# A change to a kernel

A Trainium2 kernel in Tile. Each change is traced through the code before it is run; then its result is given, and at the end why.

## The inputs

From the reference program:

~~~python
D_MODEL = 1024
BATCH = 1
SEQ = 128
DEPTH = 2
DEC_BATCH = 1
DEC_SEQ = 512
PAST_LEN = 128
GRID_W = 64
HEAD_DIM = 64
N_HEADS_A = 16
N_KV_A = 4
WINDOW = 128
BLOCK = 128
N_HEADS_B = 16
WIN_R = 8
WIN_C = 16
D_FF = 2816
CONV_W = 3
ROPE_BASE = 10000.0
EPS = 1e-6
SCALE = HEAD_DIM ** -0.5
N_A = (DEPTH + 1) // 2
N_B = DEPTH // 2
kernel_name = 'hybrid_prefix_diffusion_step'
_drawn_inputs = setup_inputs
def setup_inputs(seed: int = 0) -> dict:
    key = jax.random.key(seed)
    ks = jax.random.split(key, 26)
    f32 = jnp.float32
    def nrm(k, shape, scale):
        return jax.random.normal(k, shape, f32) * scale
    qkv_a = (N_HEADS_A + 2 * N_KV_A) * HEAD_DIM
    qkv_b = 3 * N_HEADS_B * HEAD_DIM
    return {
        'x_prompt': nrm(ks[0], (BATCH, SEQ, D_MODEL), 1.0),
        'x_sample': nrm(ks[1], (DEC_BATCH, DEC_SEQ, D_MODEL), 1.0),
        'cache_k_a': nrm(ks[2], (DEC_BATCH, N_A, PAST_LEN, N_KV_A, HEAD_DIM), 1.0),
        'cache_v_a': nrm(ks[3], (DEC_BATCH, N_A, PAST_LEN, N_KV_A, HEAD_DIM), 1.0),
        'cache_k_b': nrm(ks[4], (DEC_BATCH, N_B, PAST_LEN, N_HEADS_B, HEAD_DIM), 1.0),
        'cache_v_b': nrm(ks[5], (DEC_BATCH, N_B, PAST_LEN, N_HEADS_B, HEAD_DIM), 1.0),
        'c': nrm(ks[6], (DEC_BATCH, D_MODEL), 1.0),
        'c_ctx': nrm(ks[7], (D_MODEL,), 1.0),
        'norm_attn_w': 1.0 + nrm(ks[8], (DEPTH, D_MODEL), 0.05),
        'norm_ffn_w': 1.0 + nrm(ks[9], (DEPTH, D_MODEL), 0.05),
        'w_ada': nrm(ks[10], (DEPTH, D_MODEL, 6 * D_MODEL), D_MODEL ** -0.5),
        'b_ada': nrm(ks[11], (DEPTH, 6 * D_MODEL), 0.02),
        'w_qkv_a': nrm(ks[12], (N_A, D_MODEL, qkv_a), D_MODEL ** -0.5),
        'q_norm_a': 1.0 + nrm(ks[13], (N_A, HEAD_DIM), 0.05),
        'k_norm_a': 1.0 + nrm(ks[14], (N_A, HEAD_DIM), 0.05),
        'sink_a': nrm(ks[15], (N_A, N_HEADS_A), 0.5),
        'w_o_a': nrm(ks[16], (N_A, N_HEADS_A * HEAD_DIM, D_MODEL), (N_HEADS_A * HEAD_DIM) ** -0.5),
        'w_qkv_b': nrm(ks[17], (N_B, D_MODEL, qkv_b), D_MODEL ** -0.5),
        'q_norm_b': 1.0 + nrm(ks[18], (N_B, HEAD_DIM), 0.05),
        'k_norm_b': 1.0 + nrm(ks[19], (N_B, HEAD_DIM), 0.05),
        'rpb_b': nrm(ks[20], (N_B, N_HEADS_B, 2 * WIN_R - 1, 2 * WIN_C - 1), 0.5),
        'w_o_b': nrm(ks[21], (N_B, N_HEADS_B * HEAD_DIM, D_MODEL), (N_HEADS_B * HEAD_DIM) ** -0.5),
        'w_up': nrm(ks[22], (DEPTH, D_MODEL, 2 * D_FF), D_MODEL ** -0.5),
        'conv_w': nrm(ks[23], (DEPTH, CONV_W, 2 * D_FF), 0.5),
        'conv_b': nrm(ks[24], (DEPTH, 2 * D_FF), 0.02),
        'w_down': nrm(ks[25], (DEPTH, D_FF, D_MODEL), D_FF ** -0.5),
    }
def setup_inputs(seed=0):
    import zlib
    import numpy as np
    out = dict(_drawn_inputs(seed))
    spreads = {}
    factors = {'q_norm_a': 8.0, 'sink_a': 64.0, 'q_norm_b': 8.0, 'conv_b': 4.026}
    for name, (base, spread) in spreads.items():
        noise = np.random.default_rng([zlib.crc32(name.encode()), seed]).standard_normal(out[name].shape)
        drawn = base * np.exp(spread * noise) if base else spread * noise
        out[name] = __import__('jax').numpy.asarray(drawn.astype(out[name].dtype))
    for name, factor in factors.items():
        out[name] = (out[name] * factor).astype(out[name].dtype)
    return out
~~~

## The kernel

This version passes the check below. Parts that the changes do not touch are left out, as marked.

~~~python
from contextlib import ExitStack
from itertools import chain
import numpy as np
import concourse.bass as bass
import concourse.tile as tile
from concourse import bass_utils, mybir
from concourse.masks import make_identity
F32 = mybir.dt.float32
F32R = mybir.dt.float32r
AF = mybir.ActivationFunctionType
OP = mybir.AluOpType
AX = mybir.AxisListType
PSUM = bass.MemoryType.PSUM
DRAM = bass.MemoryType.DRAM
P = 128
D = 1024
NS = 512
T = 640
NT = 5
HD = 64
NF = 22
# ... lines 22 to 33 stand in the diff
B_LAG = 18
N_DVE = (3,)
# ... lines 36 to 42 stand in the diff
class Trunk:
# ... lines 44 to 50 stand in the diff
        if space is not None:
            kw["space"] = space
        if space is not DRAM:
            kw["reuse_waits"] = "tile"
# ... lines 55 to 57 left out
    def setup(self):
        nc, I = self.nc, self.I
        cp = self.cp = self.pool(self.top, "const")
        self.sm = self.pool(self.top, "small", bufs=4)
        self.ap = self.pool(self.top, "act", bufs=8)
# ... lines 63 to 70 stand in the diff
        self.identr = cp.tile([P, P], F32R, name="identr")
        nc.vector.tensor_copy(self.identr, self.ident)
        self.normw = cp.tile([P, 2, 2, 8], F32, name="normw")
        nc.sync.dma_start(self.normw, I["normw"])
        self.bcol = cp.tile([P, 2, 48], F32, name="bcol")
        nc.sync.dma_start(self.bcol, I["bcol"])
# ... lines 77 to 86 stand in the diff
        self.act_pin = ld
    def dep(self, ins, on):
        self.tc.add_manual_dep(
            ins.ins, on.ins.name,
            mybir.DependencyInfo(mybir.DependencyClass.NoSync, mybir.DependencyReason.DATA),
            reason="order")
    def dma(self, out, in_):
        i = self.nc.sync.dma_start(out, in_)
        if self.dma_chain:
            self.tc.keep_in_program_order(i)
        return i
    def mm(self, out, lhsT, rhs, start, stop):
        i = self.nc.tensor.matmul(out, lhsT, rhs, start=start, stop=stop)
        if self.chain:
            self.tc.keep_in_program_order(i)
        return i
    def tr(self, out, in_, idn):
        i = self.nc.tensor.transpose(out, in_, idn)
        if self.chain:
            self.tc.keep_in_program_order(i)
        return i
    def load_w(self, src, n, pool, lo_eng=None, stage=None, pin=False):
        nc = self.nc
        size = self.w_size
        if isinstance(pool, tuple):
            hi, lo = pool
        else:
            hi, lo = (pool.tile([P, size], F32R, name=nm, tag=nm, bufs=self.w_bufs)[:, 0:n] for nm in ("whi", "wlo"))
        if isinstance(stage, bass.AP):
            st = stage
        else:
            sp, tag, bufs = stage or (pool, "wst", self.wst_bufs)
            st = sp.tile([P, size], F32, name="wst", tag=tag, bufs=bufs)[:, 0:n]
        self.dma(st, src)
        i = nc.scalar.activation(hi, st, AF.Copy)
        if pin:
# ... lines 123 to 210 stand in the diff
        ss = self.sm.tile([P, 1], F32, name="nss", tag="nss")
        nc.scalar.activation(xn, x, AF.Square, accum_out=ss)
        nc.vector.tensor_scalar(xn, x, self.rsqrt(ss, 1, D), None, op0=OP.mult)
        for h in range(2):
            ps = self.psp.tile([P, 4, P], F32, name="ps_nt", tag="sp"[h], bufs=2)
            for c in range(4):
                self.tr(ps[:, c], xn[:, (4 * h + c) * P:(4 * h + c + 1) * P], self.ident)
            dst = xT[h][:, :, t * P:(t + 1) * P]
            if h == 0:
                nc.scalar.activation(dst, ps, AF.Copy)
            else:
                nc.vector.tensor_copy(dst, ps)
    def first_post(self, xT, hT, h, a, b, lo_eng, pin=False):
        nc = self.nc
        A = self.abA[(0, 0)]
        for lo, hi, j in ((a, min(b, NS), 0), (max(a, NS), b, 1)):
            if lo < hi:
                for c in range(4):
                    f = 4 * h + c
                    v = xT[h][:, c, lo:hi]
                    i = nc.vector.tensor_scalar(v, v, A[:, j, f:f + 1], self.mcol[0][:, j, f:f + 1], op0=OP.mult,
                                                op1=OP.add)
                    if pin:
                        self.tc.keep_in_program_order(i)
        v, d = xT[h][:, :, a:b], [hT[p][h][:, :, a:b] for p in range(2)]
        nc.scalar.activation(d[0], v, AF.Copy)
        lo_eng.tensor_tensor(d[1], v, _f(d[0]), OP.subtract)
    def ada_scale(self, l, s, a=0, b=8):
        if a == 0:
            self.abA[(l, s)] = self.cp.tile([P, 2, 8], F32, name=f"abA{l}{s}")
# ... lines 241 to 245 left out
        g = self.xp.tile([P, 2, D], F32, name=f"gate{l}{s}", tag="gate", bufs=1)
# ... lines 247 to 251 left out
        for _ in self.rsqrt_steps(ss, n, d, out):
# ... lines 253 to 280 left out
        nc.vector.tensor_scalar(xn, x, self.rsqrt(ss, 1, D), None, op0=OP.mult)
# ... lines 282 to 292 left out
    def norm_post(self, ps, xn, l, s, t, hT, perm=False, lo_eng=None):
# ... lines 294 to 296 left out
        A = self.abA[(l, s)]
# ... lines 298 to 314 left out
    def mm3(self, out, lh, ll, rh, rl, first, last):
        mm = self.mm
# ... lines 317 to 319 left out
    def qkv(self, hT, W, t, post, ps=None):
# ... lines 321 to 332 left out
    def load_group(self, name, g, W=None, t=None, pin=False, lo_eng=None):
        which = range(4) if t is None else {0: (0,), 1: (1,), 4: (2, 3)}[t]
# ... lines 335 to 358 left out
    def o_first(self, l, wo, of, xsrc, xdst):
# ... lines 360 to 362 left out
        W = self.load_o(wo, 0)
# ... lines 364 to 379 left out
    def x_update(self, ps, x, t, h, gate, pool_add=True):
# ... lines 381 to 386 left out
    def proj_part(self, hl, W, xs, t, gate):
        hi, lo = hl
        n = len(W)
        sl = slice(t * P, (t + 1) * P)
        for h in range(2):
            ps = self.psp.tile([P, 512], F32, name="ps_dn", tag="dn", bufs=2)
            cs = slice(h * 512, (h + 1) * 512)
            for k in range(n):
                self.mm3(ps, hi[:, k, sl], lo[:, k, sl], W[k][0][:, cs], W[k][1][:, cs], k == 0, k == n - 1)
            self.x_update(ps, xs[t], t, h, gate)
            yield h
    def a_setup(self, pin=False):
        nc, I, mp = self.nc, self.I, self.mp
# ... lines 400 to 410 left out
        wr = mp.tile([P, 2, 2, HD], F32, name="wrowA")
# ... lines 412 to 435 left out
        nc, mp = self.nc, self.mp
        st = {}
# ... lines 438 to 451 left out
        ps = self.psp.tile([P, 512], F32, name="ps_tr", tag="tr", bufs=1)
# ... lines 453 to 456 left out
    def a_place(self, st, t):
# ... lines 458 to 462 left out
        pt = self.psp.tile([P, 512], F32, name="ps_tr", tag="tr", bufs=1)
# ... lines 464 to 470 left out
        nc, mp = self.nc, self.mp
# ... lines 472 to 513 left out
    A_WIN = {0: (0, 3, 384, (0, 1, 5)), 1: (0, 4, 128, (0, 1, 5, 2)), 2: (128, 4, 128, (1, 5, 2, 3)),
             3: (256, 3, 0, (5, 2, 3)), 4: (640, 1, 0, (4,))}
    def a_score(self, st, g, b, sc):
        nc, mp = self.nc, self.mp
        k0, nb, m0, blocks = self.A_WIN[b]
# ... lines 519 to 551 left out
    def a_pv(self, st, g, b, sc, of):
        nc, mp = self.nc, self.mp
        k0, nb, m0, blocks = self.A_WIN[b]
# ... lines 555 to 559 left out
        for i in range(nb + lag):
# ... lines 561 to 565 left out
            if i < nb:
                pp = self.psp.tile([P, 512], F32, name="ps_p", tag="p", bufs=2)
                for h in range(4):
                    self.tr(pp[:, h * P:(h + 1) * P], sc[h][:, i * P:(i + 1) * P], self.ident)
                ph, pl = (x[:, self.ring % 5] for x in self.ptr)
                self.ring += 1
                nc.scalar.activation(ph, pp, AF.Copy)
                nc.vector.tensor_tensor(pl, pp, _f(ph), OP.subtract)
                pts.append((ph, pl))
            if i < nb + lag - 1:
                yield
# ... lines 577 to 579 left out
        nc.scalar.activation(dst, po3[0:64], AF.Copy)
        nc.vector.tensor_tensor(dst, dst, po3[64:128], OP.add)
        yield
    KU_B = {0: (1,), 1: (3,), 2: (5,), 3: (0, 6), 4: (8,), 5: (2, 4, 7)}
    def b_scratch(self, r):
# ... lines 585 to 588 left out
        if r < 8:
            self.dma(self.toep[:, r].rearrange("h (u k) -> h u k", k=8), self.I["rpbp"][:, :, 7 - r:15 - r])
        else:
            qc = r - 8
            self.dma(self.btab[qc * 8:qc * 8 + 8],
                              self.toep.rearrange("h r u -> r h u")[:, :, (15 - qc) * 8:(15 - qc) * 8 + 256])
    def b_setup(self):
        nc, I, mp = self.nc, self.I, self.mp
        self.qTr = self.ap.tile([P, 2, 2, T], F32R, name="qTr", tag="act")
        self.hsb = self.ap.tile([P, NT, 3, P], F32R, name="hsb", tag="act")
        self.ring = 0
        self.maskB = mp.tile([P, 3, 2, P], F32, name="maskB")
        nc.sync.dma_start(self.maskB, I["maskB"])
# ... lines 602 to 610 stand in the diff
        nc, mp, I = self.nc, self.mp, self.I
        st = {"h": [None, None], "n": 0}
        st["y"] = mp.tile([P, NT, 4, HD], F32, name="yb", tag="yb", bufs=2)
        st["v"] = mp.tile([P, 2, 6, P], F32R, name="vb", tag="vb", bufs=self.vb_bufs)
        st["kvc"] = kvc = mp.tile([P, 2, 2, HD], F32, name="kvc", tag="kvc", bufs=1)
        nc.sync.dma_start(kvc[:, 0], I["ckb"][:, 2 * G:2 * G + 2])
        nc.sync.dma_start(kvc[:, 1], I["cvb"][:, 2 * G:2 * G + 2])
        st["kc"] = kc = mp.tile([P, 2, 2, HD], F32R, name="kcb", tag="kcb", bufs=2)
        self.tc.keep_in_program_order(nc.scalar.activation(kc[:, :, 0], kvc[:, 0], AF.Copy))
        nc.gpsimd.tensor_tensor(kc[:, :, 1], kvc[:, 0], _f(kc[:, :, 0]), OP.subtract)
        self.split_v(st["v"][:, :, 5], kvc[:, 1], nc.gpsimd, pin=True)
        return st
    def b_post(self, st, G, t, ps):
# ... lines 624 to 631 stand in the diff
        if t == 4:
            vo = self.sm.tile([P, 2, HD], F32, name="kvo", tag="kvo", bufs=1)
            nc.scalar.activation(vo, ps[:, 256:384].rearrange("p (h d) -> p h d", d=HD), AF.Copy)
        ss = self.sm.tile([P, 8], F32, name="ssa", tag="ssa")
        nc.vector.tensor_reduce(out=ss[:, 0:4], in_=sq.rearrange("p (h d) -> p h d", d=HD), axis=AX.X, op=OP.add)
        r = self.rsqrt(ss[:, 0:4], 4, HD)
        (nc.vector if G < Y_DVE_GROUPS else nc.gpsimd).tensor_tensor(y, y, r[:, :, None].to_broadcast([P, 4, HD]), OP.mult)
# ... lines 639 to 641 left out
    def b_head(self, st, e):
        nc, mp = self.nc, self.mp
# ... lines 644 to 646 left out
        def split(a, b):
            assert st["n"] >= b
            n = b - a
            yq = y[:, a:b, e][:, :, None, :].to_broadcast([P, n, 2, HD])
            yk = y[:, a:b, 2 + e]
            q0, q1 = (hs[:, a:b, i].rearrange("p t (a d) -> p t a d", a=2) for i in range(2))
            nc.scalar.activation(q0, yq, AF.Copy)
            nc.scalar.activation(hs[:, a:b, 2, 0:HD], yk, AF.Copy)
# ... lines 655 to 660 left out
        hd["qT"], hd["kT"], hd["ready"], hd["blocks"] = qT, kT, False, 0
        hd["ph"] = mp.tile([P, 13, P], F32R, name="phb", tag="phb", bufs=self.ptb_bufs)
        hd["pl"] = mp.tile([P, 13, P], F32R, name="plb", tag="plb", bufs=self.ptb_bufs)
        yield
# ... lines 665 to 693 left out
    B_WIN = {0: (0, 0, (0, 1, 2)), 1: (1, 6, (0, 2, 1)), 2: (3, 6, (0, 2, 1)), 3: (5, 3, (0, 1, 2))}
    BV = ((0, 2, 1, 0), (6, 9, 2, 1), (3, 5, 1, 2))
    def b_bias(self, h, w):
# ... lines 697 to 700 left out
        b2 = self.base.rearrange("p (u k) -> p u k", u=2)
        self.nc.gpsimd.tensor_tensor(self.bv[:, a:z:step], self.maskB[:, m], b2, OP.subtract)
    def b_score(self, st, i):
        nc, mp = self.nc, self.mp
        assert st["ready"]
        qT, kT = st["qT"], st["kT"]
        ps = self.psp.tile([P, 512], F32, name="ps_s", tag="s", bufs=2)
        m = self.sm.tile([P, 1], F32, name="bm", tag="bm")
        l = self.sm.tile([P, 1], F32, name="bl", tag="bl")
        if i < 4:
            u0, b0, order = self.B_WIN[i]
            out, n = ps[:, 0:384], 384
            rhs = kT[:, u0:u0 + 3].rearrange("p u k -> p (u k)")
        else:
            out, n, order = ps[:, 0:256], 128, (0,)
# ... lines 716 to 745 left out
        st = sts[G]["h"][e]
# ... lines 747 to 754 left out
        for kb, out, sel in jobs:
# ... lines 756 to 773 left out
    def up(self, hT, W, out):
        ps = self.psp.tile([P, 1024], F32, name="ps_up", tag="up", bufs=3)
        out.append(ps[:, 192:832])
        w = 1024 if len(W) == 1 else 768
        for h in range(2):
            o = ps[:, 192 + h * 320:512 + h * 320]
            sl = slice(h * 320, (h + 1) * 320)
            for c in range(8):
# ... lines 782 to 784 left out
                mm = self.mm
# ... lines 786 to 789 left out
    def conv(self, u, f, pool):
# ... lines 791 to 794 left out
        for a, b in ((0, NS), (NS, T)):
            nc.vector.scalar_tensor_tensor(z[:, a + 1:b], u[:, a:b - 1], w[:, 0:1], z[:, a + 1:b], op0=OP.mult, op1=OP.add)
            nc.vector.scalar_tensor_tensor(z[:, a:b - 1], u[:, a + 1:b], w[:, 2:3], z[:, a:b - 1], op0=OP.mult, op1=OP.add)
        return z
    def ffn(self, l, hT, xs, groups, first, ahead, after):
        nc, fp = self.nc, self.fp
        gate = None
        f = 0
        for gi, n in enumerate(groups):
            gh = self.ap.tile([P, 4, T], F32R, name="gh", tag="act")
            gl = self.ap.tile([P, 4, T], F32R, name="gl", tag="act")
            for k in range(n):
                zz = []
                for ff in (f + k, f + k + NF):
                    if first:
                        u = first.pop(0)
                    else:
                        u = []
                        w = ahead.pop(0) if ahead else self.load_w(self.I["wup"][l, ff], 1024, self.wp)
                        for _ in self.up(hT, [w], u):
                            pass
                    zz.append(self.conv(u[0], ff, fp))
                    after("up")
                silu = nc.scalar.activation(zz[0], zz[0], AF.Silu)
                nc.vector.tensor_tensor(zz[0], zz[0], zz[1], OP.mult)
                nc.scalar.activation(gh[:, k], zz[0], AF.Copy)
                nc.gpsimd.tensor_tensor(gl[:, k], zz[0], _f(gh[:, k]), OP.subtract)
            last = gi == len(groups) - 1
            if last:
                self.pin_exp(silu)
            W = [self.load_w(self.I["wdown"][l, f + k], 1024, self.wp) for k in range(n)]
            f += n
            if gate is None:
                gate = self.load_gate(l, 1)
            if last:
# ... lines 830 to 840 stand in the diff
        k.setup()
        adactx = top.enter_context(ExitStack())
        k.adp = k.pool(adactx, "ada")
        xin = [I["x"][t * P:(t + 1) * P] for t in range(NT)]
        c2 = top.enter_context(ExitStack())
        k.wst_bufs, k.w_bufs, k.w_size = 2, 6, 768
# ... lines 847 to 853 stand in the diff
            sp = k.pool(c1, "start", side="right")
# ... lines 855 to 874 stand in the diff
                    k.first_post(xT, hT, 0, i * P, i * P + P, nc.gpsimd, pin=True)
                else:
# ... lines 877 to 883 stand in the diff
            k.mp = k.pool(c2, "mixa", side="right")
            k.qT_bufs, k.pexp_bufs = 3, 4
            k.a_setup(pin=True)
# ... lines 887 to 893 stand in the diff
            for n in range(21):
                g, t = n // 5, n % 5
                u = n - 4
                if t == 0 and 0 < g < 4:
                    sts.append(k.a_begin(g))
                if n == 19:
                    k.dma_chain = False
                if n in (4, 14):
                    ofs.append(k.ap.tile([P, 4, T], F32, name="of", tag="act"))
                gens = {"T": place, "S": iter(()), "V": iter(()), "Q": iter(()), "A": steps}
                if 0 <= u + 1 < 20:
                    scs[u + 1] = []
                    gens["S"] = k.a_score(sts[(u + 1) // 5], (u + 1) // 5, (u + 1) % 5, scs[u + 1])
                if u >= 0:
                    gens["V"] = k.a_pv(sts[u // 5], u // 5, u % 5, scs[u], ofs[u // 10])
                if g < 4:
                    place = iter(())
# ... lines 911 to 917 stand in the diff
                    gens["S"] = chain(gens["S"], *(k.a_score(st, 3, v - 15, scs[v]) for v in (18, 19)))
                    gens["V"] = chain(gens["V"], *(k.a_pv(st, 3, v - 15, scs[v], ofs[1]) for v in (17, 18, 19)))
                    gens["O"] = k.o_first(0, "woa", ofs[0], xin, k.xd[0])
                    run(gens, SLOTS["AT"])
# ... lines 922 to 924 left out
                if g < 3 and t in (0, 1, 4):
                    Wn = k.load_group("wqa", g + 1, Wn if t else None, t)
                if t == 4 and g < 3:
                    W = Wn
            k.chain = False
            for _ in steps:
                pass
# ... lines 932 to 935 left out
def mixer_b(nc, k, tc, top, hT, W):
        I = k.I
        with ExitStack() as c2:
            k.wst_bufs, k.w_bufs, k.w_size = 2, 6, 768
            cw = top.enter_context(ExitStack())
            k.wp = k.pool(cw, "wb")
            k.mp = k.pool(c2, "mixb", side="right")
            k.vb_bufs, k.ptb_bufs, k.peb_bufs = 3, 2, 3
            for i in range(len(W), 4):
                W.append(k.load_w(I["wqb"][0, i], 768, k.wp, nc.vector if LO_DVE_SLOTS else None))
# ... lines 946 to 948 left out
            if k.q_next is not None:
                k.st_next = k.b_begin(0)
                sts.append(k.st_next)
                for _ in k.q_next:
# ... lines 953 to 959 stand in the diff
            outs = iter(())
            scs = {}
            def score(u):
# ... lines 963 to 966 left out
                yield
            def pt(u):
                k.b_pt(sts[u // 10]["h"][u // 5 % 2], u % 5, *scs.pop(u))
                yield
            for s in range(41):
                G, t = s // 5, s % 5
                if t == 0 and len(sts) <= G < 8:
                    sts.append(k.b_begin(G))
# ... lines 975 to 977 left out
                if s in (9, 29):
                    ofs.append(k.ap.tile([P, 4, T], F32, name="of", tag="act"))
                base = 2 * s - B_LAG
                gens = {"H": heads, "Q": iter(())}
                gens["S"] = chain(*(score(u) for u in (base + 2, base + 3) if 0 <= u < 80))
                gens["P"] = chain(*(pt(u) for u in (base, base + 1) if 0 <= u < 80))
# ... lines 984 to 986 left out
                gens["V"] = outs
                if G < 8:
                    st = sts[G]
                    if s != 4 or k.q_next is None:
                        ps = k.psp.tile([P, 512], F32, name="ps_mm", tag=Q_TAGS[s], bufs=2) if s in Q_TAGS else None
                        gens["Q"] = k.qkv(hT, W, t, lambda ps: k.b_post(st, G, t, ps), ps)
                    run(gens, SLOTS[f"b{t}"] if s != 4 else "H", only="HV")
                else:
                    for n in (12, 13, 14, 15):
                        outs = chain(outs, k.b_out(n, sts, ofs[1]))
                    gens["S"] = chain(*(score(u) for u in range(base + 2, 80)))
                    gens["P"] = chain(*(pt(u) for u in range(base, 80)))
                    gens["V"] = outs
                    gens["O"] = k.o_first(1, "wob", ofs[0], k.xd[1], k.xd[2])
                    run(gens, SLOTS["BT"])
                if G < 7 and t in (0, 1, 4):
                    Wn = k.load_group("wqb", G + 1, Wn if t else None, t, s < W_PIN_SLOTS, nc.vector if s < LO_DVE_SLOTS else None)
                if t == 4:
                    W = Wn
            k.chain = False
        finish_layer(k, 1, "wob", ofs[1], k.xd[2], cw)
def run(gens, order, only=""):
    for c in order:
        next(gens[c], None)
    for c, g in gens.items():
# ... lines 1012 to 1020 stand in the diff
        k.xp = k.pool(c, f"x{l}", side="right")
        k.fp = k.pool(c, f"ffn{l}", side="right")
        if l == 1:
# ... lines 1024 to 1030 stand in the diff
            dv = pm.rearrange("p (h c r) -> p h c r", h=8, r=2)
            sv = k.ident.rearrange("p (r h c) -> p h c r", r=2, h=8)
            nc.vector.tensor_copy(dv[:, 0:7], sv[:, 1:8])
            nc.vector.tensor_copy(dv[:, 7], sv[:, 0])
        xs = []
        for t in range(NT):
            x = k.xp.tile([P, D], F32, name="x", tag="x", bufs=5)
            nc.sync.dma_start(x, xsrc[t])
            xs.append(x)
# ... lines 1040 to 1045 stand in the diff
        k.xn_bufs = 3
        xns = {}
        def norm(t, where):
            xn = xns.pop(t)
            k.norm_post(k.norm_tr(xn, t, dn=where == "d"), xn, l, 1, t, hT)
        def product(t, h):
            ps = k.psp.tile([P, 512], F32, name="ps_dn", tag="dn", bufs=2)
            for _ in k.o_product(ps, hl, W[h], t):
                pass
            k.x_update(ps, xs[t], t, h, k.gateo, pool_add=False)
            if h == 1:
                xns[t] = k.norm_stat(xs[t], k.fp)
# ... lines 1058 to 1060 left out
        for c_ in OPROJ.split():
# ... lines 1062 to 1064 left out
            elif c_[0] == "w":
                src = k.I["wup"][l, (0, NF, 1)[i]]
                stage = ust[:, 768 * i:768 * i + 768], (ust[:, 2304:2560] if i == 0 else None)
                ups.append(k.up(hT, [k.load_w(src[:, a:b], b - a, k.wp, None, s)
                                     for a, b, s in ((0, 768, stage[0]), (768, 1024, stage[1]))], first[i]))
            elif c_[0] == "u":
                next(ups[i])
            else:
                product(int(c_[0]), i)
        for u in ups:
            for _ in u:
                pass
        ust = k.ap.tile([P, 4 * T], F32, name="ust", tag="act")
        ahead = []
        for i in range(2):
            wx = k.ap.tile([P, 4 * T], F32R, name="wx", tag="act")
            ahead.append(k.load_w(k.I["wup"][l, (NF + 1, 2)[i]], 1024, (wx[:, 0:1024], wx[:, 1024:2048]), None,
                                  ust[:, 1024 * i:1024 * i + 1024]))
        cw.close()
        k.wst_bufs, k.w_bufs, k.w_size = 2, 5, 1024
# ... lines 1085 to 1099 stand in the diff
            for _ in steps:
                pass
            if l == 0:
                k.ada_scale(1, 0)
                k.ada_scale(1, 1)
                k.hT_next = k.new_hT("hB")
                wx = [k.ap.tile([P, 4 * T], F32R, name="wxb", tag="act") for _ in range(2)]
                at = [w[:, i * 768:(i + 1) * 768] for w in wx for i in range(3)]
                k.W_next = [k.load_w(k.I["wqb"][0, i], 768, tuple(at[2 * i:2 * i + 2]), None,
                                     k.adp.tile([P, 1024], F32, name="wxs", tag="adst", bufs=4)[:, 0:768])
# ... lines 1110 to 1112 left out
            def part(t, h, ks):
                sl, cs = slice(t * P, (t + 1) * P), slice(h * 512, (h + 1) * 512)
                for i in ks:
                    k.mm3(bank[t, h], g[0][:, i, sl], g[1][:, i, sl], W[i][0][:, cs], W[i][1][:, cs], i == 0, i == 3)
            def done(t, h):
                k.x_update(bank.pop((t, h)), xs[t], t, h, gate, pool_add=False)
                if l == 1:
                    sl = slice(h * 512, (h + 1) * 512)
                    o = k.O["out_1_dram"][0, t * P:(t + 1) * P, sl] if t < 4 else k.O["out_0_dram"][0, :, sl]
                    nc.sync.dma_start(o, xs[t][:, sl])
                elif h == 1:
                    nc.sync.dma_start(k.xd[1][t], xs[t])
                    xns[t] = k.norm_stat(xs[t], k.fp)
            def norm_b(t):
                xn = xns.pop(t)
                k.norm_post(k.norm_tr(xn, t, True), xn, 1, 0, t, k.hT_next, True, nc.vector if t in N_DVE else None)
            def q_next(n):
                if k.q_next is None:
                    k.q_next = k.qkv(k.hT_next, k.W_next, 4, lambda ps: k.b_post(k.st_next, 0, 4, ps),
                                     k.psp.tile([P, 512], F32, name="ps_mm", tag="dn", bufs=2))
                for _ in range(n):
                    next(k.q_next)
            up = k.psp.tile([P, 2, 512], F32, name="ps_dn", tag="up", bufs=3)
            for w in LAST.split():
                if w[0] in "nq":
                    if l == 0:
                        (norm_b if w[0] == "n" else q_next)(int(w[1]))
                    continue
                t, h = int(w[0]), int(w[1])
                if (t, h) not in bank:
                    bank[t, h] = up[:, h] if t == 4 else k.psp.tile([P, 512], F32, name="ps_dn", tag="dn", bufs=2)
                part(t, h, {"a": range(3), "b": (3,), "": range(4)}[w[2:]])
                if w[2:] != "a":
                    done(t, h)
            k.chain = False
# ... lines 1148 to 1156 stand in the diff
    f = np.float32
# ... lines 1158 to 1163 stand in the diff
    o["wada"] = a["w_ada"].reshape(2, 4, 2, P, 12, 512).transpose(0, 4, 1, 3, 2, 5)
    w = a["w_qkv_a"][0]
    w = np.concatenate([w[:, :1024].reshape(D, 4, 256), w[:, 1024:1280].reshape(D, 4, 64),
                        w[:, 1280:].reshape(D, 4, 64)], -1)
    o["wqa"] = w.reshape(4, 2, P, 4, 384).transpose(3, 0, 2, 1, 4).reshape(4, 4, P, 768)
    w = a["w_qkv_b"][0].reshape(D, 3, 8, 128).transpose(0, 2, 1, 3).reshape(D, 8, 384)
    o["wqb"] = w.reshape(4, 2, P, 8, 384).transpose(3, 0, 2, 1, 4).reshape(8, 4, P, 768)
    wo = a["w_o_a"][0].reshape(2, 2, 4, HD, D).transpose(0, 2, 1, 3, 4), a["w_o_b"][0]
    for n, w in zip(("woa", "wob"), wo):
        o[n] = w.reshape(2, 4, P, 2, 512).transpose(0, 3, 2, 1, 4).reshape(2, 2, P, 2048)
    o["wup"] = a["w_up"].reshape(2, 8, P, 44, P).transpose(0, 3, 2, 1, 4).reshape(2, 44, P, D)
    o["wdown"] = a["w_down"].reshape(2, NF, P, D)
    o["conv"] = np.concatenate([a["conv_w"], a["conv_b"][:, None]], 1).reshape(2, 4, 44, P).transpose(0, 3, 2, 1)
    sw = np.arange(HD).reshape(2, 2, 16)[:, ::-1].reshape(HD)
    o["wrowA"] = np.stack([np.stack([v, v[sw]]) for v in (a["q_norm_a"][0], a["k_norm_a"][0])])
    o["wrowB"] = np.stack([a["q_norm_b"][0], a["k_norm_b"][0]])
# ... lines 1180 to 1184 left out
    o["rpbp"] = np.pad(a["rpb_b"][0].transpose(0, 2, 1), ((0, 0), (8, 8), (0, 0)))
    t = np.arange(NS)
    fr = (f(10000.0) ** (-np.arange(16, dtype=f) / f(16))).astype(f)
    ar, ac = ((pos.astype(f)[:, None] * fr).astype(f) for pos in (t // 64, t % 64))
    cos = np.concatenate([np.cos(ar), np.cos(ar), np.cos(ac), np.cos(ac)], 1)
    sin = np.concatenate([-np.sin(ar), np.sin(ar), -np.sin(ac), np.sin(ac)], 1)
    o["rope"] = np.stack([cos, sin]).astype(f).reshape(2, 4, P, HD).transpose(2, 0, 1, 3)
    q, kk = np.arange(P)[:, None], np.arange(P)[None, :]
    z = np.zeros((P, P), f)
    pv = np.where(kk >= q, f(0), f(-NEG))
    nx = np.where(kk <= q, f(0), f(-NEG))
    o["maskA"] = np.concatenate([z, pv, z, z, nx, z], 1)
    qc = (np.arange(P) // 8)[:, None]
    kc = (np.arange(256) // 8)[None, :] - 8
# ... lines 1199 to 1205 left out
def kernel(**inputs):
    import concourse.bacc as _bacc
    nc = _bacc.Bacc("TRN2", target_bir_lowering=False, num_devices=1)
    arrays, I, O = {}, {}, {}
    for name, a in layout(inputs).items():
        arrays[f"in_{name}_dram"] = a
        I[name] = nc.dram_tensor(f"in_{name}_dram", a.shape, mybir.dt.from_np(a.dtype), kind="ExternalInput").ap()
    for i, shape in enumerate(_OUTS):
        n = f"out_{i}_dram"
        O[n] = nc.dram_tensor(n, shape, F32, kind="ExternalOutput").ap()
# ... lines 1216 to 1219 left out
~~~

## The check

Each version is built for the chip and then run in the instruction-level simulator with its race detector on. The run must end, and the outputs must be finite and agree with the reference within bounds. A version can fail by a data race, a semaphore race, a deadlock, NaN or inf, wrong values, a read of memory that it has not written, or a refusal by the build. The simulator fills memory that was never written with NaN and refuses most reads of bytes that still belong to an earlier tile. Tile gives a tile its slot at its first write; tiles of one tag take their slots in the order in which the code first writes them, while other ready work may be reordered; a deadlock over slots is found when the kernel is built. The race detector takes semaphore waits and drains, with what follows from them, as order. Queue order serves between TensorE's matmuls and transposes, except in the row-tile case below; on another engine it does not order a compute instruction's write after an earlier compute instruction's read, whatever the distance. It also counts as data races, when nothing orders them, two engines on one PSUM bank and 32-partition quadrant, reads included; two matmuls from different row tiles of one tiling mode into one bank and quadrant; and two Pool instructions in which different Q7 cores both read or both write the same 16 partitions, the cores being counted from each operand's start partition. A wait on an engine's compute instruction covers its earlier compute instructions. Most reads of SBUF or PSUM bytes last written under another tensor's name are refused, padding included.

## Change 1, to the kernel above

~~~diff
--- before.py
+++ after.py
@@ -22,12 +22,15 @@
 EPS = 1e-6
 NEG = -1.0e30
 TU = 47
-SLOTS = {"A0": "QQQQQQQQATT", "A1": "QQAQAQQAQQTQT", "A2": "QQAQAQQAQQTQT", "A3": "QSQASQQQSQQQTTSAA", "AT": "SSVOOVVSVOSOOTVVOOSOVSTVVOSVSOOOVVSOVSOVVSSOVOOVOVOOOV",
-       "a0": "VSQQSQVVSASVVTQQVTQQQQ", "a1": "QSSVVQQAVSVSQQQQVTQVQT", "a2": "SQVQQSVSAVSQQVVTQQQTVQ",
-       "a3": "QQVSSQQAVVVSVVSQQQQTTQ", "a4": "SSQQQVVSSVQQQAVVQTVQTQ",
-       "b0": "SVQQSQHPPVQQQQVQ", "b1": "VQHPSQQSHPQQVQQHV", "b2": "QHVQSPSQHQVQVQHPQ",
-       "b3": "HHSQVSQHPQQQVQVHQP", "b4": "SHPQQVSVQQHQQVQPH", "BT": "OSPOPSSVOOSOPVVSSOHHPOHPVOOHPOPOHVOOHOOPHSOSVHHSVVPOHOSVHPSHPOOHPOHSSOPVSVSPOVSPOOOVPPOOPVVVOOV"}
-START = "p p x0 p x1 d p n0 x2 n1 p p x3 d n2 p p x4 n3 p n4 s f0 p d w0 p w1 f1 f4 q d f2 f3 p w2 w3 d p"
+SLOTS = {"A0": "QQQQQQQQTT", "A1": "QQQQQQQTQT", "A2": "QQQQQQQTQT", "A3": "QSQSQQQSQQQTTS",
+         "AT": "SSVOOVVSVOSOOTVVOOSOVSTVVOSVSOOOVVSOVSOVVSSOVOOVOVOOOV",
+         "a0": "VSQQSQVVSSVVTQQVTQQQQ", "a1": "QSSVVQQVSVSQQQQVTQVQT", "a2": "SQVQQSVSVSQQVVTQQQTVQ",
+         "a3": "QQVSSQQVVVSVVSQQQQTTQ", "a4": "SSQQQVVSSVQQQVVQTVQTQ",
+         "b0": "SVQQSQHPPVQQQQVQ", "b1": "VQHPSQQSHPQQVQQHV", "b2": "QHVQSPSQHQVQVQHPQ",
+         "b3": "HHSQVSQHPQQQVQVHQP", "b4": "SHPQQVSVQQHQQVQPH",
+         "BT": "OSPOPSSVOOSOPVVSSOHHPOHPVOOHPOPOHVOOHOOPHSOSVHHSVVPOHOSVHPSHPOOHPOHSSOPVSVSPOVSPOOOVPPOOPVVVOOV"}
+ADA_SLOTS, ADA_PLACES = (1, 3, 5, 8, 11, 14), (4, 10)
+START = "p p x0 p p x1 p p n0 x2 n1 p p x3 n2 p x4 n3 n4 p s f0 w0 w1 p p f1 f4 p f2 f3 q p w2 w3 p p"
 LO_DVE_SLOTS = 2
 Y_DVE_GROUPS = 1
 Q_TAGS = {1: "p", 3: "p"}
@@ -36,7 +39,7 @@
 W_PIN_SLOTS = 1
 O_DVE = (), (0, 2)
 LAST = "40a 41a 00a 01a 40b 41b 00b 01b 10 11 n4 20 n0 21 30 n1 31 n2 q6 n3"
-ADA_STEPS = [1, 1, 1, 2, 1, 1, 1, 1]
+ADA_UPS = (0, 1, 3, 4, 6, 7, 8, 9, 11, 12, 14, 15, 17, 18, 20, 21, 23, 24, 26, 27, 29, 30, 32, 33), (0, 1, 3, 4)
 OPROJ = "00 10 20 01 11 21 n0 30 n1 40 w0 n2 31 41 w1 u0 n3d w2 u1 n4d u2 u0 u1 u2"
 def _f(ap):
     return ap.bitcast(F32)
@@ -44,7 +47,7 @@
     def __init__(self, nc, tc, I, O, ctx):
         self.nc, self.tc, self.I, self.O = nc, tc, I, O
         self.top = ctx
-        self.act_pin = self.q_next = None
+        self.act_pin = self.q_next = self.ada_next = None
         self.chain = self.dma_chain = False
     def pool(self, ctx, name, bufs=1, space=None, side=None):
         kw = dict(name=name, bufs=bufs)
@@ -63,8 +66,9 @@
         self.dp = self.pool(self.top, "dram", space=DRAM)
         craw = cp.tile([P, 8, 2], F32, name="craw")
         nc.sync.dma_start(craw, I["c2"])
-        self.cT = cp.tile([P, 8, 2], F32, name="cT")
-        silu = nc.scalar.activation(self.cT, craw, AF.Silu)
+        self.cT = cp.tile([P, 8, 32], F32, name="cT")
+        nc.vector.memset(self.cT, 0.0)
+        silu = nc.scalar.activation(self.cT[:, :, 0:2], craw, AF.Silu)
         self.pin_exp(silu)
         self.ident = cp.tile([P, P], F32, name="ident")
         make_identity(nc, self.ident)
@@ -77,10 +81,8 @@
         self.mcol = [cp.tile([P, 2, 48], F32, name=f"mcol{l}") for l in range(2)]
         self.abA = {}
         self.gd = self.dp.tile([2, 2, 2, D], F32, name="gd")
-        self.e01 = e = cp.tile([P, 2, 2], F32, name="e01")
-        nc.vector.memset(e, 0.0)
-        for j in range(2):
-            nc.vector.memset(e[:, j, j:j + 1], 1.0)
+        self.sel = cp.tile([P, 2], F32, name="sel")
+        nc.sync.dma_start(self.sel, I["sel"])
     def pin_exp(self, after):
         ld = self.nc.scalar.preload_act_table_set("natural_log_exp_and_others")
         self.dep(ld, after)
@@ -123,88 +125,63 @@
             self.tc.keep_in_program_order(i)
         (lo_eng or nc.gpsimd).tensor_tensor(lo, st, _f(hi), OP.subtract)
         return hi, lo
-    def ada_dve(self, l, n):
-        nc, ad = self.nc, self.adp
-        acc = ad.tile([P, 2, 512], F32, name="adacc", tag="adst", bufs=4)
-        for i in range(4):
-            st = self.ada_tile(ad, l, n, i)
-            for k in range(2):
-                kc = 2 * i + k
-                for j in range(2):
-                    col = self.cT[:, kc, j:j + 1]
-                    if kc == 0:
-                        ins = nc.vector.tensor_scalar(acc[:, j], st[:, k], col, None, op0=OP.mult)
-                    else:
-                        ins = nc.vector.scalar_tensor_tensor(acc[:, j], st[:, k], col, acc[:, j], op0=OP.mult, op1=OP.add)
-                    self.tc.keep_in_program_order(ins)
-            yield
-        ps = self.ps1("ps_ada")
-        if (n // 2) % 3 == 2:
-            for j in range(2):
-                self.mm(ps[0:2], self.e01[:, j], acc[:, j], start=(j == 0), stop=(j == 1))
-            row = ad.tile([2, 512], F32, name="adrow", tag="adrow", bufs=1)
-            nc.vector.tensor_copy(row, ps[0:2])
-            self.ada_done(l, n, row)
-        else:
-            for m in range(4):
-                for j in range(2):
-                    self.mm(ps[:, 2 * m + j:2 * m + j + 1], acc[:, j, m * P:(m + 1) * P], self.e01[:, 0, 0:1], True, True)
-            self.ada_cols(l, n, ps)
+    def ada_tiles(self, l, n):
+        return [self.ada_tile(self.adp, l, n, i) for i in range(4)]
     def ada_tile(self, pool, l, n, i, tag="adst", bufs=4):
         st = pool.tile([P, 2, 512], F32, name="adst", tag=tag, bufs=bufs)
         self.dma(st, self.I["wada"][l, n, i])
         return st
-    def ada_ahead(self, l, blocks, ahead):
-        q = []
-        for n in blocks:
+    def ada_sums(self, ps, tiles, which):
+        for q in range(2):
+            for i in which:
+                self.mm(ps[32 * i:32 * i + 32], self.cT[:, 2 * i + q], tiles[i][:, q], start=(q == 0), stop=(q == 1))
+    def ada_row(self, l, n, ps, on_act):
+        row = self.adp.tile([P, 512], F32, name="adrow", tag="adrow", bufs=1)
+        if (n // 2) % 3 == 2:
+            self.dma(row[98:99], self.I["b_ada"][l, n * 512:n * 512 + 512].partition_broadcast(1))
+        if on_act:
+            self.nc.scalar.activation(row[0:98], ps[0:98], AF.Copy)
+        else:
+            self.nc.vector.tensor_copy(row[0:98], ps[0:98])
+        return row
+    def ada_queue(self, blocks, on_act, tag, bufs):
+        tiles = self.ada_next or self.ada_tiles(*blocks[0])
+        self.ada_next = None
+        for i, (l, n) in enumerate(blocks):
+            ps = self.psp.tile([P, 512], F32, name="ps_ada", tag=tag, bufs=bufs)
+            self.ada_sums(ps, tiles, range(4))
+            row = self.ada_row(l, n, ps, on_act)
+            if i + 1 < len(blocks):
+                tiles = self.ada_tiles(*blocks[i + 1])
+            yield
+            self.ada_done(l, n, row, ps)
+            yield
+    def ada_first(self, pool, order):
+        for n, tag in order:
+            ps = self.psp.tile([P, 512], F32, name="ps_row", tag=tag, bufs=2 if tag == "mm" else 1)
+            tiles = []
             for i in range(4):
-                q.append(self.ada_tile(self.adp, l, n, i))
-                if len(q) > ahead:
-                    yield q.pop(0)
-        yield from q
-    def ada_pe(self, l, n):
-        nc, ad = self.nc, self.adp
-        row = ad.tile([2, 512], F32, name="adrow", tag="adrow", bufs=1)
-        for i in range(4):
-            w = next(self.ada_in)
-            ps = self.ps1("ps_ada")
-            for q in range(2):
-                self.mm(ps[0:2], self.cT[:, 2 * i + q], w[:, q], start=(q == 0), stop=(q == 1))
-            if i == 0:
-                nc.vector.tensor_copy(row, ps[0:2])
-            else:
-                nc.vector.tensor_tensor(row, ps[0:2], row, OP.add)
-            yield
-        self.ada_done(l, n, row)
-        yield
-    def ada_done(self, l, n, row):
+                tiles.append(self.ada_tile(pool, 0, n, i, "load", 12))
+                if i % 2:
+                    self.ada_sums(ps, tiles, (i - 1, i))
+                if i == 3:
+                    row = self.ada_row(0, n, ps, True)
+                yield
+            self.ada_done(0, n, row, ps)
+    def ada_done(self, l, n, row, ps):
         nc = self.nc
         if (n // 2) % 3 == 2:
-            br = self.adp.tile([2, 512], F32, name="brow", tag="brow", bufs=1)
-            nc.sync.dma_start(br, self.I["b_ada"][l, n * 512:n * 512 + 512].partition_broadcast(2))
-            nc.vector.tensor_tensor(br, row, br, OP.add)
-            nc.sync.dma_start(self.gd[l, n // 6, :, (n % 2) * 512:(n % 2) * 512 + 512], br)
+            self.mm(ps[0:2], self.sel[0:99], row[0:99], True, True)
+            nc.vector.tensor_copy(row[0:2], ps[0:2])
+            self.dma(self.gd[l, n // 6, :, (n % 2) * 512:(n % 2) * 512 + 512], row[0:2])
         else:
-            pt = self.ps1("ps_ada")
             for m in range(4):
-                self.tr(pt[:, 2 * m:2 * m + 2], row[:, m * P:(m + 1) * P], self.ident[0:2, 0:2])
-            self.ada_cols(l, n, pt)
+                self.mm(ps[:, 2 * m:2 * m + 2], row[0:98, m * P:(m + 1) * P], self.sel[0:98], True, True)
+            self.ada_cols(l, n, ps)
     def ada_cols(self, l, n, ps):
         self.nc.vector.tensor_tensor(self.mcol[l][:, :, 4 * n:4 * n + 4],
                                      ps[:, 0:8].rearrange("p (m j) -> p j m", j=2),
                                      self.bcol[:, l, 4 * n:4 * n + 4][:, None, :].to_broadcast([P, 2, 4]), OP.add)
-    def ada_first(self, pool, order):
-        for n in order:
-            ps = self.psp.tile([P, 512], F32, name="ps_row", tag="mm", bufs=2)
-            for i in range(4):
-                w = self.ada_tile(pool, 0, n, i, "load", 13)
-                for q in range(2):
-                    self.mm(ps[0:2], self.cT[:, 2 * i + q], w[:, q], start=(i == 0 and q == 0), stop=(i == 3 and q == 1))
-                if i == 3:
-                    row = self.adp.tile([2, 512], F32, name="adrow", tag="adrow", bufs=1)
-                    self.nc.vector.tensor_copy(row, ps[0:2])
-                yield
-            self.ada_done(0, n, row)
     def first_pre(self, x, t, xT, pool):
         nc = self.nc
         xn = pool.tile([P, D], F32, name="xn", tag="xn", bufs=2)
@@ -602,9 +579,7 @@
         wr = mp.tile([P, 2, HD], F32, name="wrowB")
         nc.sync.dma_start(wr, I["wrowB"].partition_broadcast(P))
         nc.vector.tensor_scalar(wr[:, 0], wr[:, 0], -HD ** -0.5, None, op0=OP.mult)
-        self.wB = mp.tile([P, 2, 2, HD], F32, name="wB")
-        for i in range(2):
-            nc.vector.tensor_copy(self.wB[:, i], wr[:, i][:, None, :].to_broadcast([P, 2, HD]))
+        self.wB = wr
         self.bv = mp.tile([P, 9, P], F32, name="bv")
         nc.gpsimd.memset(self.bv, 0.0)
     def b_begin(self, G):
@@ -624,8 +599,9 @@
         nc, mp = self.nc, self.mp
         st["n"] += 1
         y = st["y"][:, t]
-        nc.vector.tensor_tensor(y, ps[:, 0:256].rearrange("p (h d) -> p h d", d=HD),
-                                self.wB.rearrange("p a b d -> p (a b) d"), OP.mult)
+        nc.vector.tensor_tensor(y.rearrange("p (a b) d -> p a b d", a=2),
+                                ps[:, 0:256].rearrange("p (a b d) -> p a b d", a=2, d=HD),
+                                self.wB[:, :, None, :].to_broadcast([P, 2, 2, HD]), OP.mult)
         sq = ps[:, 0:256]
         nc.scalar.activation(sq, sq, AF.Square)
         self.split_v(st["v"][:, :, t], ps[:, 256:384].rearrange("p (h d) -> p h d", d=HD))
@@ -830,11 +806,8 @@
                 after("last", (gh, gl), W, gate)
                 continue
             for t in range(NT):
-                for h in self.proj_part((gh, gl), W, xs, t, gate):
-                    if t == 2 and h == 0:
-                        after("up")
-    def ps1(self, name):
-        return self.psp.tile([P, 512], F32, name=name, tag=self.tag1, bufs=self.tag1_bufs)
+                for _ in self.proj_part((gh, gl), W, xs, t, gate):
+                    pass
 def body(nc, tc, I, O):
     with ExitStack() as top:
         k = Trunk(nc, tc, I, O, top)
@@ -847,7 +820,6 @@
         cw = top.enter_context(ExitStack())
         k.wp = k.pool(cw, "wa")
         k.psp = k.pool(c2, "psa", space=PSUM)
-        k.tag1, k.tag1_bufs = "tr", 1
         k.chain = k.dma_chain = True
         hT = k.new_hT("hA")
         with ExitStack() as c1:
@@ -855,20 +827,18 @@
             xT = [k.ap.tile([P, 4, T], F32, name=f"xT{h}", tag="act") for h in range(2)]
             xt, W, sts = [], [], []
             q0 = k.qkv(hT, W, 0, lambda ps: k.a_post(sts[0], 0, 0, ps))
-            rows, sums = k.ada_first(sp, (0, 2, 1)), k.ada_dve(0, 3)
+            rows = k.ada_first(sp, ((0, "mm"), (2, "mm"), (1, "o"), (3, "tr")))
             for w in START.split():
                 i = int(w[1:] or 0)
                 if w[0] == "p":
                     next(rows, None)
-                elif w[0] == "d":
-                    next(sums, None)
                 elif w[0] == "x":
-                    xt.append(sp.tile([P, D], F32, name="x0", tag="load", bufs=13))
+                    xt.append(sp.tile([P, D], F32, name="x0", tag="load", bufs=12))
                     k.dma(xt[-1], xin[i])
                 elif w[0] == "n":
                     k.first_pre(xt[i], i, xT, sp)
                 elif w[0] == "w":
-                    W.append(k.load_w(I["wqa"][0, i], 768, k.wp, None, (sp, "load", 13)))
+                    W.append(k.load_w(I["wqa"][0, i], 768, k.wp, None, (sp, "load", 12)))
                 elif w[0] == "s":
                     k.ada_scale(0, 0, 0, 4)
                 elif w[0] == "f":
@@ -877,7 +847,7 @@
                     for _ in range(4):
                         next(q0)
             k.ada_scale(0, 0, 4, 8)
-            k.ada_in = k.ada_ahead(0, range(4, 10), 2)
+            k.ada_next = k.ada_tiles(0, 4)
             k.first_post(xT, hT, 1, 0, P, nc.vector)
             k.first_post(xT, hT, 1, P, 2 * P, nc.gpsimd, pin=True)
         with c2:
@@ -887,7 +857,7 @@
             k.first_post(xT, hT, 1, 2 * P, NS, nc.gpsimd, pin=True)
             k.first_post(xT, hT, 1, NS, T, nc.gpsimd, pin=True)
             sts.append(k.a_begin(0))
-            steps = ada_queue(k, 0, range(4, 10), k.ada_pe)
+            steps = k.ada_queue([(0, n) for n in range(4, 10)], True, "mm", 2)
             ofs, scs = [], {}
             k.xd = [k.dp.tile([NT, P, D], F32, name=f"xd{i}") for i in range(3)]
             place = iter(())
@@ -911,7 +881,11 @@
                     st = sts[g]
                     gens["Q"] = k.qkv(hT, W, t, lambda ps: k.a_post(st, g, t, ps)) if n else q0
                     place = k.a_place(st, t)
-                    run(gens, SLOTS[f"A{n}" if n < 4 else f"a{t}"])
+                    order = SLOTS[f"A{n}" if n < 4 else f"a{t}"]
+                    if n in ADA_SLOTS:
+                        a, b = ADA_PLACES
+                        order = order[:a] + "A" + order[a:b] + "A" + order[b:]
+                    run(gens, order)
                 else:
                     for v in (18, 19):
                         scs[v] = []
@@ -953,7 +927,6 @@
                     pass
                 k.psf.close()
             k.psp = k.pool(c2, "psb", space=PSUM)
-            k.tag1, k.tag1_bufs = "tr", 1
             for w in range(3):
                 k.b_bias(0, w)
             heads = iter(())
@@ -1012,9 +985,6 @@
         if c not in only and c != "A":
             for _ in g:
                 pass
-def ada_queue(k, l, blocks, how):
-    for n in blocks:
-        yield from how(l, n)
 def finish_layer(k, l, wo, of, xsrc, cw):
     nc = k.nc
     with ExitStack() as c:
@@ -1024,7 +994,6 @@
             k.adp = k.pool(c, "ada2", side="right")
         k.psf = ExitStack()
         k.psp = k.pool(k.psf, f"psf{l}", space=PSUM)
-        k.tag1, k.tag1_bufs = "dn", 2
         k.z_bufs = 4
         if l == 0:
             pm = k.perm = k.cp.tile([P, P], F32, name="perm")
@@ -1040,6 +1009,7 @@
         hl = k.split_oT(of, l == 0)
         W = k.load_o(wo, 1)
         hT = k.new_hT(f"hF{l}")
+        k.ada_next = k.ada_tiles(l, 10)
         k.convc = k.fp.tile([P, 44, 4], F32, name="convc")
         nc.sync.dma_start(k.convc, k.I["conv"][l])
         k.chain = True
@@ -1085,15 +1055,13 @@
         k.wp = k.pool(c, f"wf{l}")
         first = list(first)
         k.chain = False
-        if l == 0:
-            steps = ada_queue_l0(k)
-        else:
-            steps = ada_queue(k, 1, range(10, 12), k.ada_dve)
-        SK = list(ADA_STEPS)
+        blocks = [(l, 10), (l, 11)] + [(1, n) for n in range(10) if l == 0]
+        steps = k.ada_queue(blocks, False, "dn", 2)
+        ups_done = iter(range(44))
         def after(kind, *args):
             if kind == "up":
-                for _ in range(SK.pop(0) if SK else 1):
-                    next(steps, None)
+                if next(ups_done) in ADA_UPS[l]:
+                    next(steps)
             else:
                 last(*args)
         def last(g, W, gate):
@@ -1148,9 +1116,6 @@
         k.ffn(l, hT, xs, (4, 4, 2, 4, 4, 4), first, ahead, after)
         if l == 1:
             k.psf.close()
-def ada_queue_l0(k):
-    yield from ada_queue(k, 0, range(10, 12), k.ada_dve)
-    yield from ada_queue(k, 1, range(0, 10), k.ada_dve)
 _OUTS = [(1, 128, 1024), (1, 512, 1024), (1, 1, 128, 4, 64), (1, 1, 128, 4, 64), (1, 1, 128, 16, 64), (1, 1, 128, 16, 64)]
 def layout(i):
     a = {k: np.asarray(v) for k, v in i.items()}
@@ -1158,6 +1123,7 @@
     o = {}
     o["x"] = np.concatenate([a["x_sample"][0], a["x_prompt"][0]], 0)
     o["c2"] = np.stack([a["c"][0], a["c_ctx"]], -1).reshape(8, P, 2).transpose(1, 0, 2)
+    o["sel"] = np.stack([(np.arange(P) % 32 == j) | (np.arange(P) == 98) for j in range(2)], 1)
     o["normw"] = np.stack([a["norm_attn_w"], a["norm_ffn_w"]], 1).reshape(2, 2, 8, P).transpose(3, 0, 1, 2)
     o["bcol"] = a["b_ada"].reshape(2, 48, P).transpose(2, 0, 1)
     o["b_ada"] = a["b_ada"]
~~~

### Trace

1. Hunks in order.
   - SLOTS loses its "A" letters, and START is rewritten. ADA_SLOTS, ADA_PLACES and ADA_UPS are new.
   - `cT` grows to [P,8,32]. `e01` goes and `sel` [P,2] arrives by DMA.
   - The ada code is replaced: `ada_sums` writes four PSUM quadrants, `ada_row` copies 98 partitions, and `ada_done` folds them through `sel`.
   - `wB` becomes [P,2,HD] with a broadcast read.
   - `ffn` loses its `after("up")` in the projection, and `ps1` goes.
   - `ada_first` covers blocks 0,2,1,3 on tags mm, mm, o, tr. Tag "load" goes from 13 to 12 slots.
   - `ada_next` preloads, `ada_queue` becomes a method, and `layout` adds `sel`.

2. Is `ada_sums` legal? `self.mm(ps[32 * i:32 * i + 32], self.cT[:, 2 * i + q], tiles[i][:, q], ...)` has K=128, M=32, N=512 fp32, which is one bank. Output starts are 0, 32, 64 and 96, all allowed column tiles. The Trainium skill's PSUM page says a first matmul clears the bits of only the quadrants it writes. So the q=0 start of i=1 leaves the group of i=0 open, and q=1 accumulates properly. All four use row tile 0, so no pair comes from different row tiles. Columns 2..31 of `cT` come from `nc.vector.memset(self.cT, 0.0)`, so partitions 2..31 of each quadrant hold zeros.

3. Does the fold add the right rows? `sel` is 1 where p%32 == j, or p == 98. Within 0..97 this takes 0,32,64,96 for j=0 and 1,33,65,97 for j=1. Row 98 carries the bias from `self.dma(row[98:99], ...)`, and only gate blocks read `row[0:99]`. The other blocks read `row[0:98]`, filled by the copy from `ps[0:98]`. Each output [128,2] at columns 2m..2m+1 is overwritten with start True and nothing accumulates, so clearing the bank's bits harms nothing. These matmuls overwrite the sums only after the copy has read them, because they need `row`. The fold closes correctly.

4. `sel` is built as a boolean array while its tile is F32. The tail of `layout` (lines 1199 to 1205) is left out, so a final conversion cannot be read, and nothing is concluded from it.

5. Row slot: `adrow` has one buffer. In `ada_queue` each block's `ada_done` is traced before the next block's `ada_row`, so the new row's first write waits only for earlier matmuls and the earlier gate DMA. The next block's weight DMAs stand before that gate DMA in the chain, but they need only `adst` slots, which the finished sums release. No cycle appears.

6. "load" with 12 slots: the 13th tile reuses the slot of the first weight tile, whose sums are issued at the second p. The x tiles are released by `n0` to `n4`, and each n stands soon after its x. No holder waits for a later loader that needs its slot.

7. Now the generator counts. In `ada_queue` each block yields twice. Blocks 4..9 give 12 yields, and six ADA_SLOTS with two "A" each give 12. Layer 0's FFN has 12 blocks, so 24 yields, and `ADA_UPS[0]` has 24 entries. Layer 1 has 2 blocks, 4 yields and 4 entries. The bare `next(steps)` never runs out, and each `ada_done` precedes its second yield. These counts agree.

8. `ada_first`: each block yields four times, and `self.ada_done(0, n, row, ps)` stands after the fourth yield, so it runs on the following `next`. Four blocks give 16 yields, and the last `ada_done` needs a 17th call. Counting p in START: "p p" 2, after x0 4, after x1 6, after n1 8, after n2 9, after n4 10, after w1 12, after f4 13, after q 14, after w3 16. The string ends there.

9. By hand: calls 1-4 are block 0. Call 5 runs done(0), and calls 5-8 are block 2. Call 9 runs done(2), and calls 9-12 are block 1. Call 13 runs done(1), and calls 13-16 are block 3. Call 16 makes block 3's last sums in "tr" and its row, and yields. done(3) would be call 17. The old string had 13 p for 12 yields, plus five d for the old block-3 sums, so both old generators did finish.

10. Is `rows` resumed elsewhere? After the loop come `k.ada_scale(0, 0, 4, 8)`, `k.ada_next = k.ada_tiles(0, 4)` and two `first_post` calls. Nothing there advances `rows`. The later queue is `[(0, n) for n in range(4, 10)]`, so block 3 is not made again. Thus `mcol[0][:, :, 12:16]` is never written by `ada_cols(0, 3, ps)`, its only visible writer.

11. Who reads those columns? Columns 0..7 are the shift that `first_post` adds through `self.mcol[0][:, j, f:f + 1]`, so columns 8..15 are the scale. Part of `ada_scale`'s body is left out, but its range 4..8 for (l,s)=(0,0) selects scale features 4..7, which are columns 12..15. The early `s` covers 0..4 and comes after done(2), at call 9, so it is safe. The later call takes four unwritten columns into `abA[(0,0)]`, and `first_post` with h=1 multiplies `xT[1]` by them.

12. What do those bytes hold? `mcol` is in the constant pool, allocated from the start and partly written, so no earlier tile owned them in the printed code. Memory never written is filled with NaN. The scale becomes NaN and spreads into `xT[1]`, `hT` and every qkv product.

13. Remaining places. The `wB` broadcast gives q,q,k,k in the order (a b), as before. It keeps one PSUM input and one SBUF input, with three free dims. The copy of `ps[0:2]` into `row[0:2]` waits for the matmul reading `row`. `ada_next` for layer l is loaded before the FFN uses it, and block (l,10) matches `blocks[0]`.

14. Weighing: the missing 17th advance is certain on every schedule. It leaves four scale columns unwritten, and the simulator's fill makes them NaN at the first use. It could also be labelled a read of unwritten memory, but the fill shows itself as NaN. The boolean `sel` is only an unseen possibility. The forecast is NaN on the way, from `ada_scale(0, 0, 4, 8)`.

Verdict before the run: it produces NaN or inf (chance of passing: 4 in 100).

### Result

The version read memory that it had not written, or went out of bounds.

~~~text
RuntimeError: Attempt to read data for sbuf tensor mcol0_83 (id: 12) accessed memory that's uninitialized
~~~

## Trying a fix

Steps 8 to 11 found it: `START` holds 16 p where `rows` needs 17, so `mcol[0][:, :, 12:16]` stays unwritten. The message's `mcol0_83` is that tile, read by `ada_scale(0, 0, 4, 8)`. The rewritten `START` must supply the missing advance.

~~~diff
--- before.py
+++ after.py
@@ -31,5 +31,5 @@
          "BT": "OSPOPSSVOOSOPVVSSOHHPOHPVOOHPOPOHVOOHOOPHSOSVHHSVVPOHOSVHPSHPOOHPOHSSOPVSVSPOVSPOOOVPPOOPVVVOOV"}
 ADA_SLOTS, ADA_PLACES = (1, 3, 5, 8, 11, 14), (4, 10)
-START = "p p x0 p p x1 p p n0 x2 n1 p p x3 n2 p x4 n3 n4 p s f0 w0 w1 p p f1 f4 p f2 f3 q p w2 w3 p p"
+START = "p p x0 p p x1 p p n0 x2 n1 p p x3 n2 p x4 n3 n4 p s f0 w0 w1 p p f1 f4 p f2 f3 q p w2 w3 p p p"
 LO_DVE_SLOTS = 2
 Y_DVE_GROUPS = 1
~~~

The 17th p runs `ada_done(0, 3, row, ps)` before `ada_scale(0, 0, 4, 8)`, so columns 12 to 15 are written first. It adds no load and no tile; the "tr" bank and the single `adrow` slot are held only until its four matmuls and `ada_cols` end, before block 4 or `a_place` need them. The other yield counts agree. What remains is a later fault that the early stop hid, such as a race or a slot cycle. Chance of passing: 82 in 100.

The patched version passed the check.

The run confirms that the 17th advance ends the refused read and that nothing it hid fails the check; the patched version was not run on a chip. The patch cures the fault and gives up no part of the change. That `ada_scale(0, 0, 4, 8)` makes the read rests on a partly left-out body, so it is only likely. No other printed place needs mending: the later yield counts agree.

## Why change 1 failed

The deciding rule is the check's: most reads of SBUF bytes that the version has not written are refused at the read, this one included. Before the change block 3 came from `ada_dve(0, 3)`, which yields four times; the fifth "d" of the old `START` ran its `ada_cols`.

By the code, a chip would be harmed too: scale features 4 to 7 would come from whatever SBUF held, with nothing to stop the run. This was not run.

The trace in hindsight. The cause was right, but the kind of failure forecast was wrong. Steps 8 and 10 decided it, with the first part of step 9. The passing run of the patched version bears them out.

Step 12 is false in "The scale becomes NaN and spreads": the read of `mcol0` was refused, so nothing spread. Step 14 is false in "the fill shows itself as NaN": the report was uninitialized memory.

Step 11 named `ada_scale` as reader with part of its body left out. Step 4's doubt about the boolean `sel` is settled for the simulator, since the patched version keeps that line. The counts of step 7 also stand in it.

To carry over. When work after a generator's last yield writes a tile and a schedule string drives it, count the string's advances against yields plus one. Where that write to an SBUF tile is missing, as here, expect the checker to refuse most first reads rather than let NaN spread.
